# A change to a kernel

A Trainium2 kernel in raw Bass. Each change is traced through the code before it is run; then its result is given, and at the end why.

## The inputs

From the reference program:

~~~python
D_MODEL = 1024
BATCH = 1
SEQ = 512
DEPTH = 1
DEC_BATCH = 1
DEC_SEQ = 1024
PAST_LEN = 128
HEAD_DIM = 64
N_Q_A = 8
N_KV_A = 2
GROUP_A = N_Q_A // N_KV_A
N_HEADS_B = 8
WIDTH_A = N_Q_A * HEAD_DIM
WIDTH_B = N_HEADS_B * HEAD_DIM
MIX_WIDTH = WIDTH_A + WIDTH_B
KV_WIDTH_A = N_KV_A * HEAD_DIM
IN_PROJ_WIDTH = WIDTH_A + 2 * KV_WIDTH_A + 3 * WIDTH_B
Q_BLOCK = 128
GRID_W = 64
ROPE_AXIS_DIM = HEAD_DIM // 2
ROPE_THETA = 10000.0
NA_KH = 8
NA_KW = 16
D_FF = 2816
CONV_W = 3
PLE_DIM = 256
EPS = 1e-6
kernel_name = "hymba_gqa_natten_convffn_ple_encoder"
_drawn_inputs = setup_inputs
def setup_inputs(seed: int = 0) -> dict:
    key = jax.random.key(seed)
    ks = jax.random.split(key, 24)
    f32 = jnp.float32
    def nrm(k, shape, scale):
        return jax.random.normal(k, shape, f32) * scale
    def gain(k, shape):
        return 1.0 + 0.05 * jax.random.normal(k, shape, f32)
    return {
        "x_prompt": nrm(ks[0], (BATCH, SEQ, D_MODEL), 1.0),
        "x_sample": nrm(ks[1], (DEC_BATCH, DEC_SEQ, D_MODEL), 1.0),
        "p_prompt": nrm(ks[2], (DEPTH, BATCH, SEQ, PLE_DIM), 1.0),
        "p_sample": nrm(ks[3], (DEPTH, DEC_BATCH, DEC_SEQ, PLE_DIM), 1.0),
        "attn_norm": gain(ks[4], (DEPTH, D_MODEL)),
        "w_in": nrm(ks[5], (DEPTH, D_MODEL, IN_PROJ_WIDTH), D_MODEL ** -0.5),
        "q_norm_a": gain(ks[6], (DEPTH, HEAD_DIM)),
        "k_norm_a": gain(ks[7], (DEPTH, HEAD_DIM)),
        "rpb_b": nrm(ks[8], (DEPTH, N_HEADS_B, 2 * NA_KH - 1, 2 * NA_KW - 1), 0.1),
        "out_norm_a": gain(ks[9], (DEPTH, WIDTH_A)),
        "out_norm_b": gain(ks[10], (DEPTH, WIDTH_B)),
        "w_out": nrm(ks[11], (DEPTH, MIX_WIDTH, D_MODEL), MIX_WIDTH ** -0.5),
        "ffn_norm": gain(ks[12], (DEPTH, D_MODEL)),
        "w_up": nrm(ks[13], (DEPTH, D_MODEL, 2 * D_FF), D_MODEL ** -0.5),
        "conv_w": nrm(ks[14], (DEPTH, CONV_W, 2 * D_FF), CONV_W ** -0.5),
        "conv_b": nrm(ks[15], (DEPTH, 2 * D_FF), 0.02),
        "w_down": nrm(ks[16], (DEPTH, D_FF, D_MODEL), D_FF ** -0.5),
        "ple_norm": gain(ks[17], (DEPTH, D_MODEL)),
        "w_ple_gate": nrm(ks[18], (DEPTH, D_MODEL, D_MODEL), D_MODEL ** -0.5),
        "w_ple": nrm(ks[19], (DEPTH, PLE_DIM, D_MODEL), PLE_DIM ** -0.5),
        "final_norm": gain(ks[20], (D_MODEL,)),
    }
def setup_inputs(seed=0):
    import zlib
    import numpy as np
    out = dict(_drawn_inputs(seed))
    spreads = {}
    factors = {'conv_b': 4.965, 'ple_norm': 21.724}
    for name, (base, spread) in spreads.items():
        noise = np.random.default_rng([zlib.crc32(name.encode()), seed]).standard_normal(out[name].shape)
        drawn = base * np.exp(spread * noise) if base else spread * noise
        out[name] = __import__('jax').numpy.asarray(drawn.astype(out[name].dtype))
    for name, factor in factors.items():
        out[name] = (out[name] * factor).astype(out[name].dtype)
    return out
~~~

## The kernel

This version passes the check below. Parts that the changes do not touch are left out, as marked.

~~~python
from contextlib import ExitStack
import numpy as np
import concourse.bass as bass
from concourse import mybir
F32 = mybir.dt.float32
F32R = mybir.dt.float32r
ALU = mybir.AluOpType
ACT = mybir.ActivationFunctionType
AXX = mybir.AxisListType.X
P = 128
D = 1024
KT = D // P
TP, TS = 512, 1024
T = TP + TS
GT = 512
G = T // GT
# ... lines 17 to 19 left out
FF = 2816
NJ = FF // P
PLE = 256
EPS = 1e-6
GRID = 64
# ... lines 25 to 29 left out
N_OUT = 8
N_FF = 3 * NJ
N_PLE = 12
OUT0 = N_IN
FF0 = OUT0 + N_OUT
PLE0 = FF0 + N_FF
# ... lines 36 to 42 left out
NA_ROWS, NA_COLS, VROWS = 8, 16, 4
# ... lines 44 to 62 left out
def build(nc, a):
    ctx = ExitStack()
    with ctx:
# ... lines 66 to 68 left out
        KB = 1024
# ... lines 70 to 98 left out
        NH = c("NH", [KT, T], F32R)
        NL = c("NL", [KT, T], F32R)
# ... lines 101 to 104 left out
        H = c("H", [KT, T])
# ... lines 106 to 162 left out
        rstd_h = c("rstd_h", [T])
# ... lines 164 to 169 left out
        ca = c("ca", [T])
        cg = c("cg", [T])
# ... lines 172 to 176 left out
        acc_g = nc.alloc_sbuf_tensor_at("acc_g", [P, 2, GT], F32, offset=X0 + 6 * KB)
# ... lines 178 to 182 left out
        PH, PL = [PH0, PH1], [PL0, PL1]
        ps = ctx.enter_context(nc.psum_tensor("ps", [P, 8, GT], F32))
# ... lines 185 to 189 left out
        def cols(g, n=GT):
            return slice(g * n, (g + 1) * n)
# ... lines 192 to 196 left out
        w_done = sem("w_done")
# ... lines 198 to 216 left out
        def split_hi(act, n, slot, scaled):
            if scaled is None:
                act.wait_ge(w_ld[slot], landed(n, slot))
            else:
                act.wait_ge(w_sc, scaled)
            at_least(act, w_done, n - 1)
            nc.scalar.activation(WH[:, slot, :], raw[:, slot, :], ACT.Copy).then_inc(w_hi, 1)
        def split_lo(dve, n, slot):
            dve.wait_ge(w_hi, n + 1)
            nc.vector.tensor_tensor(WL[:, slot, :], raw[:, slot, :], WH[:, slot, :].bitcast(F32),
                                    ALU.subtract).then_inc(w_lo, 1)
# ... lines 228 to 231 left out
        def project(out, slot, g, ks=range(KT), first=True, last=True):
            for k in ks:
                mm = three_pass(out, WH[:, slot, cols(k, P)], WL[:, slot, cols(k, P)],
                                NH[:, k, cols(g)], NL[:, k, cols(g)], first and k == ks[0], last and k == ks[-1])
            return mm
        st_mm, st_std, st_r, st_bc, st_ok = (sem(f"st_{x}") for x in ("mm", "std", "r", "bc", "ok"))
# ... lines 238 to 244 left out
        def rms_std(act, call, n, bank):
            act.wait_ge(st_mm, call)
            nc.scalar.activation(tok_std[:, 0:n], ps[:, bank, 0:n], ACT.Sqrt, bias=eps[:, 0:1]).then_inc(st_std, 1)
        def rms_recip(dve, call, n):
            dve.wait_ge(st_std, call)
            nc.vector.reciprocal(tok_r[:, 0:n], tok_std[:, 0:n]).then_inc(st_r, 1)
        def rms_spread(pe, call, b, number, bank, free=None):
            pe.wait_ge(st_r, call)
            if free is not None:
                pe.wait_ge(st_ok, free)
# ... lines 255 to 258 left out
        def rms_row(act, number, bank, dst):
            act.wait_ge(st_bc, number)
            nc.scalar.activation(dst, ps[:, bank, :], ACT.Copy).then_inc(st_ok, 1)
# ... lines 262 to 284 left out
        def group_ready(eng, n, g):
            if g == 2:
                eng.wait_ge(w_done, n + 1)
# ... lines 288 to 291 left out
        def signal_group(mm, g):
            mm.then_inc(p_rdy if g < 2 else w_done, 1)
# ... lines 294 to 374 left out
        def s1_tensor(pe):
# ... lines 376 to 395 left out
            def first_body():
# ... lines 397 to 415 left out
                mm.then_inc(w_done, 1)
# ... lines 417 to 421 left out
                mm.then_inc(w_done, 1)
                sums(2)
                spread(2)
                pe.wait_ge(st_ok, G)
# ... lines 426 to 445 left out
        def s1_scalar(act):
# ... lines 447 to 452 left out
            nc.scalar.activation(warm[:], warm[:], ACT.Copy).then_inc(begun, 1)
# ... lines 454 to 457 left out
            def x_split(g):
                for k in range(KT):
                    act.wait_ge(x_ld[k], 16 * (g + 1))
                    nc.scalar.activation(NH[:, k, cols(g)], xst[:, k, :], ACT.Copy).then_inc(x_hi, 1)
# ... lines 462 to 497 left out
            def body(i):
# ... lines 499 to 516 left out
                if i == 3:
                    act.wait_ge(mk_ld, 16)
                    nc.scalar.activation(mask_r[:], mask_in[:], ACT.Copy).then_inc(mk_hi, 1)
# ... lines 520 to 533 left out
            nc.scalar.activation(blk_r[:], blk[:], ACT.Copy).then_inc(blk_ok, 1)
# ... lines 535 to 538 left out
        def s1_vector(dve):
            def x_low(g):
                for k in range(KT):
                    dve.wait_ge(x_hi, KT * g + k + 1)
                    nc.vector.tensor_tensor(NL[:, k, cols(g)], xst[:, k, :], NH[:, k, cols(g)].bitcast(F32),
                                            ALU.subtract).then_inc(x_lo, 1)
                    if g == 0:
                        for n in range(2):
                            first_part_ready(dve, k_hi, w_hi, n, k)
                            part = cols(k, P)
                            nc.vector.scalar_tensor_tensor(WL[:, n, part], raw[:, n, part], gains[:, 0, k:k + 1],
                                                           WH[:, n, part].bitcast(F32), ALU.mult,
                                                           ALU.subtract).then_inc(w_lo if k == KT - 1 else k_lo, 1)
# ... lines 552 to 555 left out
            def square_low(i, g):
                dve.wait_ge(q_sq, (i * 3 + g) * 2 + 2)
                nc.vector.tensor_tensor(qsl[:, g % 2, :], qsq[:, g % 2, :], qsh[:, g % 2, :].bitcast(F32), ALU.subtract).then_inc(q_low, 1)
# ... lines 559 to 565 left out
            def rotary(i, g):
# ... lines 567 to 577 left out
                nc.vector.tensor_tensor(oq[:, cols(g)], qt[:, 0, :], qt[:, 1, :], ALU.add).then_inc(q_fin, 1)
            def low_head(i, g):
                dve.wait_ge(h_hi, 3 * i + g + 1)
                nc.vector.scalar_tensor_tensor(oql[:, cols(g)], oq[:, cols(g)], -QSCALE if i < NA_TILES - 1 else 1.0,
                                               oqh[:, cols(g)].bitcast(F32), ALU.mult, ALU.subtract).then_inc(h_lo, 1)
            def low_plain(i, slot, g):
# ... lines 584 to 587 left out
                if PART[i, slot] == "q":
                    nc.vector.scalar_tensor_tensor(low, whole, -QSCALE, high.bitcast(F32), ALU.mult, ALU.subtract).then_inc(HALF_LO[slot], 1)
                else:
                    nc.vector.tensor_tensor(low, whole, high.bitcast(F32), ALU.subtract).then_inc(HALF_LO[slot], 1)
            def out_plain(i, g, slot):
# ... lines 593 to 595 left out
                bank = ps[:, 3 * slot + g, :]
                dst = (ob if slot else oa)[:, cols(g)]
                r = rstd[:, cols(g)]
                if PART[i, slot] == "q":
                    dst = dst.rearrange("p (t r c) -> p r t c", r=NA_ROWS, c=NA_COLS)
                    bank, r = (x.rearrange("p (r t c) -> p r t c", r=NA_ROWS, c=NA_COLS) for x in (bank, r))
                elif ROW[i, slot] > NA_TILES:
                    dst = dst.rearrange("p (b c r) -> p b r c", c=GRID, r=VROWS)
                    bank, r = (x.rearrange("p (b r c) -> p b r c", r=VROWS, c=GRID) for x in (bank, r))
                nc.vector.tensor_tensor(dst, bank, r, ALU.mult).then_inc(HALF_EV[slot], 1)
# ... lines 606 to 646 left out
            dve.wait_ge(st_ok, 1)
# ... lines 648 to 651 left out
            dve.wait_ge(st_ok, 2)
            out_a(0, 1)
            out_plain(0, 1, 1)
            dve.wait_ge(st_ok, 3)
# ... lines 656 to 742 left out
        def new_values(kind, p, m, after, values_b, mine=range(VBLOCKS)):
# ... lines 744 to 807 left out
        def s2_pool(pool):
# ... lines 809 to 825 left out
            def add(half, p, g):
# ... lines 827 to 829 left out
                nc.gpsimd.tensor_tensor(v, v, sqo[:], ALU.add).then_inc(o_acc, 1)
# ... lines 831 to 982 left out
        def s2_scalar(act):
            def values(p, s):
                act.wait_ge(t_rdy[0], fills("A", p, ("V", s)))
                nc.scalar.activation(VA[s][:, 0:6, :], value_src(0), ACT.Copy).then_inc(t_free[0], 1)
            def values_b(p, block):
                act.wait_ge(v_rdy, value_fills(p, block) + 1)
                dst, src = value_part(block)
                nc.scalar.activation(dst, src, ACT.Copy).then_inc(v_free, 1)
# ... lines 991 to 996 left out
            def turned(kind, p, m, b):
                _, w = window(kind, m)
                act.wait_ge(t_rdy[b], fills(kind, p, ("T", m)))
                if kind == "B":
                    nc.scalar.activation(turned_dst_b(m, w), turned_src(b, len(key_blocks(w))), ACT.Copy).then_inc(t_free[b], 1)
                else:
                    src = turned_src(b, len(split_blocks(w)[b]))
                    nc.scalar.activation(turned_dst(PA, m, w, b), src, ACT.Copy).then_inc(t_free[b], 1)
            def spread_copy(p, b):
                act.wait_ge(r_rdy, p * 6 + b + 1)
                nc.scalar.activation(rspread[:], ps[:, RBANK, 0:2 * P], ACT.Copy).then_inc(o_copy, 1)
            def out_copy(p, b):
# ... lines 1009 to 1011 left out
                nc.scalar.activation(osum[cols(s, DH), :], ps[DH:P, PVBANK, :], ACT.Copy).then_inc(o_copy, 1)
# ... lines 1013 to 1053 left out
        def s2_vector(dve):
# ... lines 1055 to 1087 left out
            def out(kind, p, b):
# ... lines 1089 to 1101 left out
                nc.vector.tensor_tensor(osum[rows, :], ps[0:DH, PVBANK, :], osum[rows, :], ALU.add).then_inc(o_sum, 1)
# ... lines 1103 to 1140 left out
        e_cen, e_tap, e_gl, e_mul, e_hi, e_lo, e_rdy, e_add, f_sq, f_acc, f_hi, f_lo = (
            sem(x) for x in ("e_cen", "e_tap", "e_gl", "e_mul", "e_hi", "e_lo", "e_rdy", "e_add", "f_sq", "f_acc", "f_hi", "f_lo"))
        p_ld, p_hi, p_lo = sem("p_ld"), sem("p_hi"), sem("p_lo")
        acc_zero3, pl_rdy, gt_rdy, g_t, g_sig, g_mul, g_up, g_sq, g_acc, y_dve, y_pool, y_act, warmed = (
            sem(x) for x in ("acc_zero3", "pl_rdy", "gt_rdy", "g_t", "g_sig", "g_mul", "g_up", "g_sq", "g_acc", "y_dve", "y_pool", "y_act", "warmed"))
        CALL4, ROW4 = G + 2, G + 6
        CALL5, ROW5 = CALL4 + G, ROW4 + G
        CALL6, ROW6 = CALL5 + G, ROW5 + G
        def group_sums(pe, call, acc, g, bank):
            if g:
                pe.wait_ge(st_std, call + g - 1)
            for j in range(4):
                mm = nc.tensor.matmul(ps[:, bank, 4 * g + j:4 * g + j + 1], acc[:, cols(j, P)], ones_d[:, 0:1], start=True, stop=True)
            mm.then_inc(st_mm, 1)
        def group_std(act, call, g, bank):
            act.wait_ge(st_mm, call + g)
            nc.scalar.activation(tok_std[:, 4 * g:4 * g + 4], ps[:, bank, 4 * g:4 * g + 4], ACT.Sqrt, bias=eps[:, 0:1]).then_inc(st_std, 1)
        def group_recip(dve, call, g):
            dve.wait_ge(st_std, call + g)
            nc.vector.reciprocal(tok_r[:, 4 * g:4 * g + 4], tok_std[:, 4 * g:4 * g + 4]).then_inc(st_r, 1)
        def s3_sync(sp):
            for k in range(KT):
                sp.wait_ge(oh_lo, (G - 1) * KT + k + 1)
                nc.sync.dma_start(H[:, k, :], a["xT"][cols(k, P), :]).then_inc(x_ld[k], 16)
# ... lines 1165 to 1167 left out
        def s3_pool(pool):
            pool.sem_inc(h_acc, 1)
            pool.wait_ge(pv_done, NPAIR * 6)
            nc.gpsimd.memset(rstd_h[:], 0.0).then_inc(acc_zero, 1)
            pool.wait_ge(acc_zero, 1)
            def body(i, last=False):
                for second in range(2):
                    if not last:
                        scale_weight(pool, i * 2 + (OUT0 + 2 + second), second, 1, None)
                    for g in range(G):
# ... lines 1178 to 1180 left out
                        nc.gpsimd.tensor_tensor(rstd_h[:, cols(g)], rstd_h[:, cols(g)], sqh[:, (3 * second + g) % 2, :],
                                                ALU.add).then_inc(h_acc, 1)
# ... lines 1183 to 1188 left out
        LAST_M = KT - 1
        LAST_C = LAST_M * G
        def last_out_ready(eng, g):
            if g < 2:
                eng.wait_ge(o_rdy, 2 * LAST_M + g + 1)
            else:
                eng.wait_ge(w_done, OUT0 + N_OUT)
        def s3_tensor(pe):
            def spread(n):
                rms_spread(pe, G + 1, ROWS_IN_TURN[n], G + n + 1, 7 - n % 2, G + n - 1 if n > 1 else None)
            def first_tile_out():
                pe.wait_ge(w_lo, OUT0 + 1)
                for g in range(G):
# ... lines 1202 to 1207 left out
                    mm.then_inc(o_rdy if g < 2 else w_done, 1)
# ... lines 1209 to 1214 left out
            def body(i, first=False):
                for second in range(2):
# ... lines 1217 to 1221 left out
                    for g in range(G):
# ... lines 1223 to 1226 left out
                        mm.then_inc(o_rdy if g < 2 else w_done, 1)
# ... lines 1228 to 1230 left out
        def s3_scalar(act):
            act.wait_ge(pv_done, NPAIR * 6)
            for g in range(G):
                act.wait_ge(o_done, NPAIR * 6 - (G - 1 - g) + O_FREE)
                for k in range(KT):
                    nc.scalar.activation(NH[:, k, cols(g)], H[:, k, cols(g)], ACT.Copy).then_inc(oh_hi, 1)
                if g == 0:
                    act.wait_ge(o_done, NPAIR * 6 + O_FREE)
                    act.wait_ge(o_acc, NPAIR * G - 1 + ACC_FREE_O)
                    nc.scalar.activation(sqo[:], H[:, NPAIR - 1, cols(G - 1)], ACT.Square).then_inc(o_sq, 1)
# ... lines 1241 to 1243 left out
            def squares(i, second):
                for g in range(G):
# ... lines 1246 to 1248 left out
                    src = H[:, bass.ds(i * 2 + second, 1), cols(g)].rearrange("p a n -> p (a n)")
                    nc.scalar.activation(sqh[:, (3 * second + g) % 2, :], src, ACT.Square).then_inc(h_sq, 1)
            def body(i):
                for second in range(2):
                    n = i * 2 + (OUT0 + second)
                    if not isinstance(i, int) or second:
                        split_hi(act, n + 1, 1 - second, n + 2)
# ... lines 1256 to 1260 left out
            split_hi(act, OUT0 + LAST_M, 1, OUT0 + LAST_M + 1)
            squares(i, 0)
            split_hi(act, FF0, 0, FF0 + 1)
            for g in range(G):
                last_out_ready(act, g)
                if g == 2:
                    split_hi(act, FF0 + 1, 1, FF0 + 2)
                for k in range(KT):
                    if k == LAST_M:
                        act.wait_ge(h_up, LAST_C + g + 1)
                        act.wait_ge(h_acc, LAST_C + g)
                        nc.scalar.activation(sqh[:, (3 + g) % 2, :], H[:, k, cols(g)], ACT.Square).then_inc(h_sq, 1)
                    nc.scalar.activation(NH[:, k, cols(g)], H[:, k, cols(g)], ACT.Copy).then_inc(n_hi, 1)
        def s3_vector(dve):
            for g in range(G):
                for k in range(KT):
                    dve.wait_ge(oh_hi, KT * g + k + 1)
                    nc.vector.tensor_tensor(NL[:, k, cols(g)], H[:, k, cols(g)], NH[:, k, cols(g)].bitcast(F32),
                                            ALU.subtract).then_inc(oh_lo, 1)
            rms_recip(dve, G + 1, 24)
            def merge(i, second, g):
                c = i * 6 + (3 * second + g)
                if isinstance(i, int) and i == 0 and second == 0:
                    dve.wait_ge(st_ok, G + 2 * (g + 1))
# ... lines 1285 to 1288 left out
                nc.vector.tensor_tensor(to[:, g % 2, 0, :], to[:, g % 2, 0, :], to[:, g % 2, 1, :],
                                        ALU.add).then_inc(r_t, 1)
# ... lines 1291 to 1293 left out
                h = H[:, bass.ds(i * 2 + second, 1), cols(g)].rearrange("p a n -> p (a n)")
                nc.vector.tensor_tensor(h, h, to[:, g % 2, 0, :], ALU.add).then_inc(h_up, 1)
            def body(i, seconds=(0, 1)):
                for second in seconds:
                    n = i * 2 + (OUT0 + second)
                    if not isinstance(i, int) or i or second:
                        split_lo(dve, n + 1, 1 - second)
                    for g in range(G):
                        if g < 2:
                            dve.wait_ge(o_rdy, i * 4 + (2 * second + g + 1))
                        else:
                            dve.wait_ge(w_done, n + 1)
# ... lines 1306 to 1313 left out
            split_lo(dve, FF0, 0)
            for g in range(G):
                last_out_ready(dve, g)
                merge(i, 1, g)
                for k in range(KT):
                    if (g, k) == (1, 4):
                        split_lo(dve, FF0 + 1, 1)
                    dve.wait_ge(n_hi, KT * g + k + 1)
                    nc.vector.tensor_tensor(NL[:, k, cols(g)], H[:, k, cols(g)], NH[:, k, cols(g)].bitcast(F32),
                                            ALU.subtract).then_inc(n_lo, 1)
        H_FREE = KT * G + 2
        DOWN_BANKS = [(6, 7, 1, 2, 0)[c % 5] for c in range(KT * G)]
        LAST_IN = [max(c for c in range(KT * G) if DOWN_BANKS[c] == bank) for bank in range(3)]
        NTILE = KT * G
        LAST_J = NJ - 1
# ... lines 1329 to 1334 stand in the diff
            with eng.Fori(0, (NJ - 2) // 2) as q:
                body(q * 2 + 1, 0)
                body(q * 2 + 2, 1)
        def s4_sync(sp):
            with sp.Fori(0, (N_FF - 2) // 2) as i:
                load_weight(sp, i * 2 + (FF0 + 2), 0)
                load_weight(sp, i * 2 + (FF0 + 3), 1)
            load_weight(sp, PLE0, 0)
            load_weight(sp, PLE0 + 1, 1)
            sp.wait_ge(u_done, 2 * NJ + 1)
            nc.sync.dma_start(rstd_h[:], a["pT"][0:P, :]).then_inc(p_ld, 16)
            sp.wait_ge(p_lo, 1)
            nc.sync.dma_start(rstd_h[:], a["pT"][P:2 * P, :]).then_inc(p_ld, 16)
        def s4_pool(pool):
            pool.sem_inc(h_add, H_FREE)
# ... lines 1350 to 1356 left out
            scale_weight(pool, PLE0 + 1, 1, 3, None)
            for g in range(G):
                for m in range(1, KT):
                    pool.wait_ge(f_sq, KT * g + m + 1)
                    if m == 1:
                        if g == 2:
                            pool.wait_ge(st_mm, CALL5)
                        ins = nc.gpsimd.tensor_tensor(acc_g[:, g % 2, :], sqe[0][:], sqe[1][:], ALU.add)
                    else:
                        pool.wait_ge(f_acc, (KT - 1) * g + m - 1)
                        ins = nc.gpsimd.tensor_tensor(acc_g[:, g % 2, :], acc_g[:, g % 2, :], sqe[m % 2][:], ALU.add)
                    ins.then_inc(f_acc, 1)
        def s4_tensor(pe):
            def norm_sums(g):
                pe.wait_ge(h_acc, LAST_C + g + 2)
                group_sums(pe, CALL4, rstd_h[:, cols(g)], g, 6)
            def norm_row(g):
                rms_spread(pe, CALL4 + g, g, ROW4 + g + 1, 7, ROW4 + g if g else None)
            for g in range(G):
                pe.wait_ge(n_lo, KT * (g + 1))
                for second in range(2):
                    bank = 3 * second + g
                    if g == 0:
                        pe.wait_ge(w_lo, FF0 + second + 1)
                    pe.wait_ge(r_free, 2 * LAST_C + bank + 1)
                    mm = project(ps[:, bank, :], second, g)
                    if g == G - 1:
                        mm.then_inc(w_done, 1)
# ... lines 1385 to 1392 left out
            def up(n, slot, bank, freed, added=None):
                pe.wait_ge(w_lo, n + 1)
                pe.wait_ge(u_done, freed)
                for g in range(G):
                    if added is not None:
                        pe.wait_ge(h_add, added * NTILE + (LAST_IN[g] + 1 + H_FREE))
                    mm = project(ps[:, bank + g, :], slot, g)
                mm.then_inc(w_done, 1)
            def down(n, slot, j):
                pe.wait_ge(w_lo, n + 1)
                pe.wait_ge(m_lo, j + 1)
                for c in range(NTILE):
                    m, g = divmod(c, G)
                    bank = DOWN_BANKS[c]
                    before = [x for x in range(c) if DOWN_BANKS[x] == bank]
                    if before or bank >= 6:
# ... lines 1409 to 1411 left out
                    mm = three_pass(ps[:, bank, :], WH[:, slot, cols(m, P)], WL[:, slot, cols(m, P)], MH[:, cols(g)],
                                    ML[:, cols(g)], True, True)
                    mm.then_inc(d_rdy if c < NTILE - 1 else w_done, 1)
            pe.wait_ge(st_ok, ROW4 + G)
# ... lines 1416 to 1424 left out
            pe.wait_ge(w_lo, WD_A + 1)
            pe.wait_ge(m_lo, LAST_J)
            pe.wait_ge(h_add, (LAST_J - 1) * NTILE + H_FREE)
            for g in range(G):
                for m in (range(KT) if g < 2 else [*range(1, KT), 0]):
                    bank = END_BANKS[m]
                    if g:
                        pe.wait_ge(e_add, KT * (g - 1) + m + 1)
                    elif bank < 6:
                        pe.wait_ge(u_done, 2 * LAST_J + (1 if bank < 3 else 2 if bank == 3 else 3))
                    if (g, m) == (2, 0):
                        pe.wait_ge(st_std, CALL5)
                    mm = three_pass(ps[:, bank, :], WH[:, 0, cols(m, P)], WL[:, 0, cols(m, P)], MH[:, cols(g)], ML[:, cols(g)],
                                    True, False)
                if g == G - 1:
                    mm.then_inc(w_done, 1)
                if g == 0:
                    pe.wait_ge(w_lo, WD_B + 1)
                pe.wait_ge(e_lo, 1 if g == 0 else 2)
                for m in range(KT):
                    mm = three_pass(ps[:, END_BANKS[m], :], WH[:, 1, cols(m, P)], WL[:, 1, cols(m, P)],
                                    NH[:, LAST_M, cols(g)], NL[:, LAST_M, cols(g)], False, True)
                    mm.then_inc(w_done if (g, m) == (G - 1, KT - 1) else e_rdy, 1)
                    if (g, m) == (1, 4):
                        pe.wait_ge(e_add, KT + 1)
                        pe.wait_ge(f_acc, KT - 1)
                        group_sums(pe, CALL5, acc_g[:, 0, :], 0, END_BANKS[0])
        def end_ready(eng, g, m):
            if (g, m) == (G - 1, KT - 1):
                eng.wait_ge(w_done, WD_B + 1)
            else:
                eng.wait_ge(e_rdy, KT * g + m + 1)
        def s4_scalar(act):
            for g in range(G):
                group_std(act, CALL4, g, 6)
            for g in range(G):
                rms_row(act, ROW4 + g + 1, 7, rstd_h[:, cols(g)])
            def centre(j, gate):
                act.wait_ge(u_done, j * 2 + 1 + gate)
                f = j + NJ * gate
                if gate:
# ... lines 1466 to 1468 left out
                nc.scalar.activation((cg if gate else ca)[:], u[:], ACT.Identity, bias=convb[:, bass.ds(f, 1)],
                                     scale=convw[:, bass.ds(f, 1), 1:2].rearrange("p a b -> p (a b)")).then_inc(c_ok, 1)
            def gate_out(j):
                centre(j, 1)
                act.wait_ge(tap, j * 8 + 8)
                nc.scalar.activation(cg[:], cg[:], ACT.Gelu_apprx_tanh).then_inc(gl_ok, 1)
                act.wait_ge(mul_ok, j + 2)
                act.wait_ge(w_done, first_tile(j + 1))
                nc.scalar.activation(MH[:], ca[:], ACT.Copy).then_inc(m_hi, 1)
            split_hi(act, FF0 + 2, 0, FF0 + 3)
            act.wait_ge(h_acc, NTILE + 1)
            centre(0, 0)
            def body(j, odd, last=False):
                n = first_tile(j)
                scaled = FF0 + 1 + j * 2
                split_hi(act, n + 1, 1 - odd, scaled + 1)
                gate_out(j - 1)
                split_hi(act, n + 2, odd, None)
                centre(j, 0)
                split_hi(act, n + 3, 1 - odd, None if last else scaled + 2)
            in_pairs(act, body)
            body(LAST_J, 0, True)
            f = LAST_J + NJ
            act.wait_ge(mul_ok, LAST_J + 1)
            for x, chunk in enumerate(CHUNKS):
# ... lines 1494 to 1521 stand in the diff
            def taps(j, gate, n):
                dve.wait_ge(w_done, n + 1)
                at_least(dve, tap, j * 8 + 4 * gate)
                nc.vector.tensor_tensor(u[:], flat(ps[:, 3 * gate:3 * gate + 3, :]), rstd_h[:], ALU.mult).then_inc(u_done, 1)
                dve.wait_ge(c_ok, j * 2 + 1 + gate)
                f = j + NJ * gate
                buf = cg if gate else ca
                t0 = j * 8 + 4 * gate
                for x, (w, to_, from_) in enumerate((
                        (0, slice(1, TP), slice(0, TP - 1)), (0, slice(TP + 1, T), slice(TP, T - 1)),
                        (2, slice(0, TP - 1), slice(1, TP)), (2, slice(TP, T - 1), slice(TP + 1, T)))):
                    if x > 1:
                        dve.wait_ge(tap, t0 + x - 1)
                    nc.vector.scalar_tensor_tensor(buf[:, to_], u[:, from_], convw[:, bass.ds(f, 1), w:w + 1].rearrange("p a b -> p (a b)"),
                                                   buf[:, to_], ALU.mult, ALU.add).then_inc(tap, 1)
            def gate_out(j, n):
                taps(j, 1, n)
                dve.wait_ge(gl_ok, j + 1)
                nc.vector.tensor_tensor(ca[:], ca[:], cg[:], ALU.mult).then_inc(mul_ok, 1)
                dve.wait_ge(m_hi, j + 1)
                nc.vector.tensor_tensor(ML[:], ca[:], MH[:].bitcast(F32), ALU.subtract).then_inc(m_lo, 1)
            def add_down(j, n, split_next):
                for c in range(NTILE):
# ... lines 1545 to 1547 left out
                    else:
                        dve.wait_ge(w_done, n + 1)
                    h = H[:, m, cols(g)]
                    nc.vector.tensor_tensor(h, h, ps[:, DOWN_BANKS[c], :], ALU.add).then_inc(h_add, 1)
                    if c == 3:
                        split_lo(dve, *split_next)
            dve.wait_ge(st_ok, ROW4 + G)
            dve.wait_ge(h_up, NTILE)
            split_lo(dve, FF0 + 2, 0)
            taps(0, 0, FF0)
            def front(j, odd):
                n = first_tile(j)
                split_lo(dve, n + 1, 1 - odd)
                if isinstance(j, int) and j == 1:
                    gate_out(0, FF0 + 1)
                else:
                    gate_out(j - 1, n - 2 if not isinstance(j, int) or j > 1 else FF0 + 1)
                split_lo(dve, n + 2, odd)
# ... lines 1566 to 1571 left out
            f = LAST_J + NJ
            dve.wait_ge(w_done, WD_A)
            dve.wait_ge(tap, LAST_J * 8 + 4)
            for x, chunk in enumerate(CHUNKS):
                nc.vector.tensor_tensor(u[:, chunk], flat(ps[:, 3:6, :])[:, chunk], rstd_h[:, chunk], ALU.mult).then_inc(u_done, 1)
            def end_tap(x, w):
                lo, hi = CHUNKS[x].start, CHUNKS[x].stop
                to_, from_ = (slice(lo + 1, hi), slice(lo, hi - 1)) if w == 0 else (slice(lo, hi - 1), slice(lo + 1, hi))
                if w == 0:
                    dve.wait_ge(e_cen, x + 1)
                else:
                    dve.wait_ge(e_tap, 2 * x + 1)
                nc.vector.scalar_tensor_tensor(cg[:, to_], u[:, from_], convw[:, f, w:w + 1], cg[:, to_], ALU.mult,
                                               ALU.add).then_inc(e_tap, 1)
            def end_mul(x):
                dve.wait_ge(e_gl, x + 1)
                nc.vector.tensor_tensor(ca[:, CHUNKS[x]], ca[:, CHUNKS[x]], cg[:, CHUNKS[x]], ALU.mult).then_inc(e_mul, 1)
            def end_low(x):
                dve.wait_ge(e_hi, x + 1)
                nc.vector.tensor_tensor(NL[:, LAST_M, CHUNKS[x]], ca[:, CHUNKS[x]], NH[:, LAST_M, CHUNKS[x]].bitcast(F32),
# ... lines 1592 to 1604 stand in the diff
            def rest(g, m):
# ... lines 1606 to 1626 stand in the diff
        SUM_BANK, ROW_BANKS = 0, (3, 1, 4)
        Y_DVE = (KT, 6, 6)
        def gate_ready(eng, q, x):
            s, g = UNITS[q][x]
            if g == G - 1:
                eng.wait_ge(w_done, PLE0 + 3 * q + 2 + s)
            else:
                eng.wait_ge(gt_rdy, 4 * q + sum(y[1] < G - 1 for y in UNITS[q][:x + 1]))
        def plane(q, x):
            s, g = UNITS[q][x]
            return 3 * s + g
        def s5_sync(sp):
            for n in range(PLE0 + 2, NW):
                load_weight(sp, n, n % 2)
            for g in range(G):
                for m in range(KT):
# ... lines 1643 to 1646 left out
                    nc.sync.dma_start(a["yT"][cols(m, P), cols(g)], H[:, m, cols(g)]).then_inc(stored, 16)
            sp.wait_ge(stored, 16 * KT * G)
        def s5_pool(pool):
            pool.wait_ge(st_mm, CALL5 + 2)
            nc.gpsimd.memset(acc_h[:], 0.0).then_inc(acc_zero3, 1)
            for n in range(PLE0 + 2, NW):
                if (n - PLE0) % 3:
                    scale_weight(pool, n, n % 2, 3, None)
            for g in range(1, G):
                pool.wait_ge(st_ok, ROW6 + g + 1)
                pool.wait_ge(y_act, KT * (g + 1) - sum(Y_DVE[:g + 1]))
                for m in range(Y_DVE[g], KT):
                    h = H[:, m, cols(g)]
                    nc.gpsimd.tensor_tensor(h, h, rstd_h[:, cols(g)], ALU.mult).then_inc(y_pool, 1)
        def s5_tensor(pe):
            def ple(q, c, ks):
                s, g = divmod(c, G)
                slot = (PLE0 + 3 * q) % 2
                for k in ks:
                    w = cols(2 * s + k, P)
                    mm = three_pass(ps[:, c, :], WH[:, slot, w], WL[:, slot, w], PH[k][:, cols(g)], PL[k][:, cols(g)], k == 0, k == 1)
                if k:
                    mm.then_inc(pl_rdy if c < 5 else w_done, 1)
            def gate(q, x, bank):
# ... lines 1671 to 1699 stand in the diff
                    for c in range(6):
                        pe.wait_ge(g_mul, 6 * (q - 1) + UNITS[q - 1].index(divmod(c, G)) + 1)
                        ple(q, c, (0, 1))
# ... lines 1703 to 1708 stand in the diff
                    if q == NQ - 1 and x in (3, 5):
                        g = (x - 3) // 2
                        rms_spread(pe, CALL6 + g, g, ROW6 + g + 1, ROW_BANKS[g])
            pe.wait_ge(g_acc, 6 * NQ)
            group_sums(pe, CALL6, acc_h[:, cols(2)], 2, SUM_BANK)
            rms_spread(pe, CALL6 + 2, 2, ROW6 + 3, ROW_BANKS[2])
        def s5_scalar(act):
            def row5(g):
                act.wait_ge(p_lo, 2)
                rms_row(act, ROW5 + g + 1, 5, rstd_h[:, cols(g)])
            def unit(q, x):
                u_ = 6 * q + x
                s, g = UNITS[q][x]
                act.wait_ge(g_t, u_ + 1)
                nc.scalar.activation(gate_t[:], gate_t[:], ACT.Sigmoid).then_inc(g_sig, 1)
                if u_ == 6 * NQ - 2:
                    group_std(act, CALL6, 1, SUM_BANK)
                if u_ == 6 * NQ - 1:
                    rms_row(act, ROW6 + 2, ROW_BANKS[1], rstd_h[:, cols(1)])
                act.wait_ge(g_up, u_ + 1)
                nc.scalar.activation(ps[:, 7 - x % 2, :], H[:, 2 * q + s, cols(g)], ACT.Square).then_inc(g_sq, 1)
                if u_ == 6 * NQ - 2:
                    nc.scalar.activation(warm[:], eps[:], ACT.Sigmoid).then_inc(warmed, 1)
# ... lines 1732 to 1741 stand in the diff
                n = PLE0 + 3 * q
                if q:
                    split_hi(act, n + 1, (n + 1) % 2, SCALED4 + 2 * q + 1)
                split_hi(act, n + 2, n % 2, SCALED4 + 2 * q + 2)
                for x in range(6):
                    unit(q, x)
                    if x == 2 and q < NQ - 1:
                        split_hi(act, n + 3, (n + 1) % 2, None)
                    if q == NQ - 1 and x == 2:
                        group_std(act, CALL6, 0, SUM_BANK)
                    if q == NQ - 1 and x == 3:
                        rms_row(act, ROW6 + 1, ROW_BANKS[0], rstd_h[:, cols(0)])
                    if q == NQ - 1 and x in (3, 5):
                        g = x // 2
                        for m in range(Y_DVE[g], KT):
                            nc.scalar.activation(H[:, m, cols(g)], H[:, m, cols(g)], ACT.Identity,
                                                 scale=final_g[:, m:m + 1]).then_inc(y_act, 1)
            act.wait_ge(warmed, 2)
            group_std(act, CALL6, 2, SUM_BANK)
            rms_row(act, ROW6 + 3, ROW_BANKS[2], rstd_h[:, cols(2)])
        def s5_vector(dve):
            def scaled(g, ms):
                for m in ms:
                    nc.vector.scalar_tensor_tensor(H[:, m, cols(g)], H[:, m, cols(g)], final_g[:, m:m + 1], rstd_h[:, cols(g)],
                                                   ALU.mult, ALU.mult).then_inc(y_dve, 1)
            def unit(q, x, early=None, late=None):
                u_ = 6 * q + x
                s, g = UNITS[q][x]
# ... lines 1770 to 1780 stand in the diff
                        dve.wait_ge(w_done, PLE0 + 3 * q + 1)
                    else:
                        dve.wait_ge(pl_rdy, 5)
                nc.vector.tensor_tensor(gate_t[:], gate_t[:], ps[:, c, :], ALU.mult).then_inc(g_mul, 1)
                dve.wait_ge(g_mul, u_ + 1)
                h = H[:, 2 * q + s, cols(g)]
# ... lines 1787 to 1799 stand in the diff
                    split_lo(dve, n + 1, (n + 1) % 2)
                if q == NQ - 1:
                    split_lo(dve, n + 2, n % 2)
                for x in range(6):
                    if q == 0 and x < G:
                        dve.wait_ge(st_ok, ROW5 + x + 1)
                    if q == NQ - 1 and x == 4:
                        dve.wait_ge(st_ok, ROW6 + 1)
                    if q == NQ - 1 and x == 4:
                        scaled(0, range(2))
                        unit(q, x, (0, [2]), (0, [3]))
                    elif q == NQ - 1 and x == 5:
                        scaled(0, range(4, 7))
# ... lines 1813 to 1818 stand in the diff
                        split_lo(dve, n + 3, (n + 1) % 2)
                    if q == NQ - 1 and x in (2, 4):
                        group_recip(dve, CALL6, x // 2 - 1)
            dve.wait_ge(st_ok, ROW6 + 2)
            scaled(1, range(2))
            group_recip(dve, CALL6, 2)
            scaled(1, range(2, Y_DVE[1]))
            dve.wait_ge(st_ok, ROW6 + 3)
            scaled(2, range(Y_DVE[2]))
        block = ctx.enter_context(nc.Block())
        @block.sync
        def _(sp):
            s1_sync(sp)
            end_stage(sp, 0)
            s2_sync(sp)
            s3_sync(sp)
# ... lines 1835 to 1957 left out
~~~

## The check

Each version is built for the chip and then run in the instruction-level simulator with its race detector on. The run must end, and the outputs must be finite and agree with the reference within bounds. A version can fail by a data race, a semaphore race, a deadlock, NaN or inf, wrong values, a read of memory that it has not written, or a refusal by the build. The simulator fills memory that was never written with NaN and refuses most reads of bytes that still belong to an earlier tile. The race detector takes semaphore waits and drains, with what follows from them, as order. Queue order serves between TensorE's matmuls and transposes, except in the row-tile case below; on another engine it does not order a compute instruction's write after an earlier compute instruction's read, whatever the distance. It also counts as data races, when nothing orders them, two engines on one PSUM bank and 32-partition quadrant, reads included; two matmuls from different row tiles of one tiling mode into one bank and quadrant; and two Pool instructions in which different Q7 cores both read or both write the same 16 partitions, the cores being counted from each operand's start partition. A wait on an engine's compute instruction covers its earlier compute instructions. Most reads of SBUF or PSUM bytes last written under another tensor's name are refused, padding included.

## Change 1, to the kernel above

~~~diff
--- before.py
+++ after.py
@@ -1329,6 +1329,7 @@
         WD_A, WD_B = PLE0 - 2, PLE0 - 1
         END_BANKS = [6, 7, 0, 1, 2, 3, 4, 5]
         CHUNKS = [slice(0, TP), slice(TP, T)]
+        SUM_BANK5 = 6
         def first_tile(j):
             return j * 3 + (FF0 - 1)
         def in_pairs(eng, body):
@@ -1494,28 +1495,40 @@
                 act.wait_ge(u_done, 2 * LAST_J + 2 + x)
                 nc.scalar.activation(cg[:, chunk], u[:, chunk], ACT.Identity, bias=convb[:, f:f + 1],
                                      scale=convw[:, f, 1:2]).then_inc(e_cen, 1)
-            for x, chunk in enumerate(CHUNKS):
-                act.wait_ge(e_tap, 2 * x + 2)
-                nc.scalar.activation(cg[:, chunk], cg[:, chunk], ACT.Gelu_apprx_tanh).then_inc(e_gl, 1)
+            def end_gelu(x):
+                act.wait_ge(e_tap, 2 + x * 2)
+                nc.scalar.activation(cg[:, CHUNKS[x]], cg[:, CHUNKS[x]], ACT.Gelu_apprx_tanh).then_inc(e_gl, 1)
+            def end_high(x):
                 act.wait_ge(e_mul, x + 1)
-                nc.scalar.activation(NH[:, LAST_M, chunk], ca[:, chunk], ACT.Copy).then_inc(e_hi, 1)
-            act.wait_ge(p_ld, 16)
-            act.wait_ge(e_lo, 2)
-            nc.scalar.activation(PH[0][:], rstd_h[:], ACT.Copy).then_inc(p_hi, 1)
+                nc.scalar.activation(NH[:, LAST_M, CHUNKS[x]], ca[:, CHUNKS[x]], ACT.Copy).then_inc(e_hi, 1)
+            end_gelu(0)
+            end_high(0)
+            end_gelu(1)
             for g in range(G):
                 for m in range(KT):
+                    if (g, m) == (0, 2):
+                        end_high(1)
+                    if (g, m) == (0, 5):
+                        act.wait_ge(p_ld, 16)
+                        act.wait_ge(e_lo, 2)
+                        nc.scalar.activation(PH[0][:], rstd_h[:], ACT.Copy).then_inc(p_hi, 1)
+                    if (g, m) == (1, 3):
+                        group_std(act, CALL5, 0, END_BANKS[0])
+                    if (g, m) == (1, 6):
+                        split_hi(act, PLE0, 0, None)
+                    if (g, m) == (1, 7):
+                        act.wait_ge(p_ld, 32)
+                        act.wait_ge(w_done, WD_A + 1)
+                        nc.scalar.activation(PH[1][:], rstd_h[:], ACT.Copy).then_inc(p_hi, 1)
+                    if (g, m) == (2, 2):
+                        split_hi(act, PLE0 + 1, 1, FF0 + 2 * NJ + 1)
+                    if (g, m) == (2, 5):
+                        group_std(act, CALL5, 1, SUM_BANK5)
                     act.wait_ge(e_add, KT * g + m + 1)
                     nc.scalar.activation(NH[:, m, cols(g)], H[:, m, cols(g)], ACT.Copy).then_inc(f_hi, 1)
                     used = (KT - 1) * g + (max(m - 2, 1) if m > 1 else m - 1)
                     at_least(act, f_acc, used)
                     nc.scalar.activation(sqe[m % 2][:], H[:, m, cols(g)], ACT.Square).then_inc(f_sq, 1)
-                    if (g, m) == (1, KT - 1):
-                        group_std(act, CALL5, 0, END_BANKS[0])
-                        split_hi(act, PLE0, 0, None)
-                    if g == 2 and m == 5:
-                        act.wait_ge(p_ld, 32)
-                        act.wait_ge(w_done, WD_A + 1)
-                        nc.scalar.activation(PH[1][:], rstd_h[:], ACT.Copy).then_inc(p_hi, 1)
         def s4_vector(dve):
             for g in range(G):
                 group_recip(dve, CALL4, g)
@@ -1592,13 +1605,11 @@
                                         ALU.subtract).then_inc(e_lo, 1)
             end_tap(0, 0)
             end_tap(0, 2)
-            split_lo(dve, WD_B, 1)
             end_tap(1, 0)
             end_mul(0)
+            split_lo(dve, WD_B, 1)
+            end_low(0)
             end_tap(1, 2)
-            end_low(0)
-            end_mul(1)
-            end_low(1)
             def p_low(k):
                 dve.wait_ge(p_hi, k + 1)
                 nc.vector.tensor_tensor(PL[k][:], rstd_h[:], PH[k][:].bitcast(F32), ALU.subtract).then_inc(p_lo, 1)
@@ -1606,21 +1617,36 @@
                 dve.wait_ge(f_hi, KT * g + m + 1)
                 nc.vector.tensor_tensor(NL[:, m, cols(g)], H[:, m, cols(g)], NH[:, m, cols(g)].bitcast(F32),
                                         ALU.subtract).then_inc(f_lo, 1)
-            for g in range(G):
-                for m in range(KT):
-                    end_ready(dve, g, m)
-                    h = H[:, m, cols(g)]
-                    nc.vector.tensor_tensor(h, h, ps[:, END_BANKS[m], :], ALU.add).then_inc(e_add, 1)
-                    if m:
-                        rest(g, m - 1)
-                    elif g:
-                        rest(g - 1, LAST_M)
-                    if g == 0 and m == 3:
-                        p_low(0)
-                    if (g, m) == (2, 1):
-                        split_lo(dve, PLE0, 0)
-            rest(G - 1, LAST_M)
-            p_low(1)
+            def added(g, m):
+                end_ready(dve, g, m)
+                h = H[:, m, cols(g)]
+                nc.vector.tensor_tensor(h, h, ps[:, END_BANKS[m], :], ALU.add).then_inc(e_add, 1)
+            for m in range(KT):
+                added(0, m)
+                if m == 1:
+                    end_mul(1)
+                if m == 4:
+                    end_low(1)
+            p_low(0)
+            rest(0, 0)
+            for m in range(KT):
+                added(1, m)
+                if m % 2:
+                    rest(0, 1 + m // 2)
+            group_recip(dve, CALL5, 0)
+            for m in range(KT):
+                added(2, m)
+                if m == 2:
+                    split_lo(dve, PLE0, 0)
+                if m == 5:
+                    p_low(1)
+            split_lo(dve, PLE0 + 1, 1)
+            for m in range(5, KT):
+                rest(0, m)
+            for m in range(KT):
+                rest(1, m)
+                if m == 3:
+                    group_recip(dve, CALL5, 1)
         NQ = KT // 2
         SCALED4 = FF0 + 2 * NJ
         UNITS = [[(s, g) for s in range(2) for g in range(G)]] * (NQ - 1) + [[(s, g) for g in range(G) for s in range(2)]]
@@ -1671,29 +1697,30 @@
                 s, g = UNITS[q][x]
                 n = PLE0 + 3 * q + 1 + s
                 pe.wait_ge(w_lo, n + 1)
-                project(ps[:, bank, :], n % 2, g).then_inc(gt_rdy if g < G - 1 else w_done, 1)
+                for k in range(KT):
+                    if q == 0 and s == 0:
+                        pe.wait_ge(f_lo, KT * g + k + 1)
+                    mm = project(ps[:, bank, :], n % 2, g, [k], k == 0, k == KT - 1)
+                mm.then_inc(gt_rdy if g < G - 1 else w_done, 1)
             pe.wait_ge(w_lo, PLE0 + 1)
             for c in range(5):
                 pe.wait_ge(e_add, KT * (G - 1) + c + 3)
                 ple(0, c, (0,))
             pe.wait_ge(e_add, KT * (G - 1) + 1)
             pe.wait_ge(f_acc, (KT - 1) * 2)
-            group_sums(pe, CALL5, acc_g[:, 1, :], 1, 6)
+            group_sums(pe, CALL5, acc_g[:, 1, :], 1, SUM_BANK5)
             pe.wait_ge(p_lo, 2)
             for c in range(5):
                 ple(0, c, (1,))
             pe.wait_ge(e_add, KT * G)
             rms_spread(pe, CALL5, 0, ROW5 + 1, 5)
-            pe.wait_ge(f_lo, KT)
             gate(0, 0, 7)
             pe.wait_ge(f_acc, (KT - 1) * 3)
-            group_sums(pe, CALL5, acc_g[:, 0, :], 2, 6)
+            group_sums(pe, CALL5, acc_g[:, 0, :], 2, SUM_BANK5)
             rms_spread(pe, CALL5 + 1, 1, ROW5 + 2, 5, ROW5 + 1)
+            pe.wait_ge(st_std, CALL5 + 2)
+            gate(0, 1, 6)
             rms_spread(pe, CALL5 + 2, 2, ROW5 + 3, 5, ROW5 + 2)
-            pe.wait_ge(st_ok, ROW5 + 3)
-            ple(0, 5, (0, 1))
-            pe.wait_ge(f_lo, KT * G)
-            gate(0, 1, 6)
             for q in range(NQ):
                 if q:
                     pe.wait_ge(w_lo, PLE0 + 3 * q + 1)
@@ -1703,6 +1730,9 @@
                 for x in range(2 if q == 0 else 0, 6):
                     pe.wait_ge(g_acc, 6 * q + x - 1)
                     gate(q, x, 7 - x % 2)
+                    if q == 0 and x == 2:
+                        pe.wait_ge(st_ok, ROW5 + 3)
+                        ple(0, 5, (0, 1))
                     if q == NQ - 1 and x in (2, 4):
                         pe.wait_ge(g_acc, 6 * q + x)
                         group_sums(pe, CALL6, acc_h[:, cols(x // 2 - 1)], x // 2 - 1, SUM_BANK)
@@ -1732,10 +1762,8 @@
                 if u_ == 6 * NQ - 1:
                     act.wait_ge(warmed, 1)
                     nc.scalar.activation(warm[:], eps[:], ACT.Sqrt).then_inc(warmed, 1)
-            split_hi(act, PLE0 + 1, 1, SCALED4 + 1)
-            group_std(act, CALL5, 1, 6)
             row5(0)
-            group_std(act, CALL5, 2, 6)
+            group_std(act, CALL5, 2, SUM_BANK5)
             row5(1)
             row5(2)
             for q in range(NQ):
@@ -1770,11 +1798,17 @@
                 c = plane(q, x)
                 bank = ps[:, 7 - x % 2, :]
                 gate_ready(dve, q, x)
-                if x:
+                if u_:
                     dve.wait_ge(g_up, u_)
+                else:
+                    dve.wait_ge(f_acc, (KT - 1) * G)
                 nc.vector.tensor_tensor(gate_t[:], bank, rstd_h[:, cols(g)], ALU.mult).then_inc(g_t, 1)
                 if early:
                     scaled(*early)
+                if u_ == 0:
+                    group_recip(dve, CALL5, 2)
+                    for m in range(3):
+                        rest(m)
                 dve.wait_ge(g_sig, u_ + 1)
                 if x == 0 or q == 0 and c == 5 or q == NQ - 1:
                     if c == 5 or q:
@@ -1787,13 +1821,15 @@
                 nc.vector.tensor_tensor(h, h, gate_t[:], ALU.add).then_inc(g_up, 1)
                 if late:
                     scaled(*late)
+                if u_ == 0:
+                    rest(3)
+                    dve.wait_ge(acc_zero3, 1)
                 dve.wait_ge(g_sq, u_ + 1)
                 nc.vector.tensor_tensor(acc_h[:, cols(g)], acc_h[:, cols(g)], bank, ALU.add).then_inc(g_acc, 1)
-            group_recip(dve, CALL5, 0)
-            split_lo(dve, PLE0 + 1, 1)
-            group_recip(dve, CALL5, 1)
-            group_recip(dve, CALL5, 2)
-            dve.wait_ge(acc_zero3, 1)
+            def rest(m):
+                dve.wait_ge(f_hi, KT * (G - 1) + m + 1)
+                nc.vector.tensor_tensor(NL[:, m, cols(G - 1)], H[:, m, cols(G - 1)], NH[:, m, cols(G - 1)].bitcast(F32),
+                                        ALU.subtract).then_inc(f_lo, 1)
             for q in range(NQ):
                 n = PLE0 + 3 * q
                 if q:
@@ -1813,6 +1849,9 @@
                         unit(q, x, (0, [7]))
                     else:
                         unit(q, x)
+                    if x == 0 and q == 0:
+                        for m in range(4, KT):
+                            rest(m)
                     if x == 0 and q < NQ - 1:
                         split_lo(dve, n + 2, n % 2)
                     if x == 2 and q < NQ - 1:
~~~

### Trace

1. The hunks, in order.
 - SUM_BANK5 = 6 names a PSUM bank.
 - s4_scalar: the end GELU and high copies are spread into the (g, m) loop. PH[0], PH[1], split_hi(PLE0), split_hi(PLE0+1) and two group_std calls move into it. Touched: cg, ca, NH, rstd_h, e_*, p_*, w_hi, st_std.
 - s4_vector: end_tap/end_mul/end_low are reordered. The adds, `rest` (NL, f_lo), p_low, split_lo and the recips of CALL5 groups 0 and 1 are re-sequenced.
 - s5_tensor: gate waits f_lo per k when q = 0 and s = 0. gate(0, 1, 6) is moved up behind st_std. The first `ple(0, 5, (0, 1))` moves from before the q loop to x == 2.
 - s5_scalar: split_hi(PLE0+1) and group_std(CALL5, 1) are removed from the head.
 - s5_vector: an f_acc wait is added in unit 0; group_recip(CALL5, 2), `rest` for group 2 and the acc_zero3 wait move into unit 0 and just behind it.

2. End of the FFN, ScalarE against VectorE. end_gelu(0) needs e_tap 2, which end_tap(0, 2) gives. end_high(0) needs e_mul 1, which end_mul(0) gives after e_gl 1. end_low(0) needs e_hi 1. end_gelu(1) needs e_tap 4, from end_tap(1, 2). ScalarE's end_high(1) stands at (0, 2) and needs e_mul 2. VectorE issues end_mul(1) after added(0, 1), so e_add 2 lets ScalarE through (0, 1) first. end_low(1), after added(0, 4), needs e_hi 2. This chain closes.

3. Does starting the squares before e_lo 2 disturb anything? Squares from (0, 0) now write sqe, and from f_sq 2 Pool writes acc_g, while ca and cg chunk 1 are still live. u is finished: end_tap(1, 2) precedes added(0, 0), and e_add 1 covers it. The addresses of sqe, X0, PH0 and PL0 stand in lines left out, so a clash with ca or cg can be neither shown nor excluded.

4. PLE input. At (0, 5) ScalarE waits `p_ld, 16` and e_lo 2, then copies PH[0]. p_low(0) follows added(0, 7) and raises p_lo to 1, which releases the second DMA into rstd_h after both readers. At (1, 7) PH[1] waits p_ld 32 and w_done WD_A + 1. The latter comes from PE's first loop of g = 2, needing e_add 16 and st_std CALL5. The std was issued at (1, 3) from PE's sums at (1, 4), which need f_acc 7 and e_add 9. VectorE reaches added(1, 7) needing only f_hi up to 5. No cycle.

5. Weights. split_hi(PLE0) at (1, 6) needs w_done PLE0 - 1 = WD_A + 1, as in step 4. split_hi(PLE0+1) at (2, 2) needs w_done PLE0 = WD_B + 1, raised by PE's last matmul of (2, 7). That second loop needs only e_lo 2, so ScalarE is released. VectorE's split_lo calls wait w_hi PLE0 + 1 and PLE0 + 2, in that order.

6. group_std(CALL5, 1) at (2, 5) needs PE's second sums. PE needs w_lo PLE0 + 1 (after added(2, 2)), e_add 23 and f_acc 14. f_acc 14 needs f_sq 16 from ScalarE's (1, 7), already past. VectorE's p_low(1) at m = 5 needs p_hi 2, also past. Bank 6 is free after e_add 17, so this closes too.

7. f_lo order: rest(0, 0), (0, 1..4), (0, 5..7), then (1, 0..7), then group 2 in stage 5. The count equals KT*g + m + 1 throughout, so the per-k waits in gate name the right tile.

8. H written by unit 0. `dve.wait_ge(f_acc, (KT - 1) * G)` gives 21, so all ScalarE squares and preceding NH copies are done. VectorE's own reads are covered by `dve.wait_ge(g_mul, u_ + 1)` before the add. That is sound.

9. Head of s5_tensor. gate(0, 0, 7) needs f_lo 8. The third sums need f_acc 21 and st_std CALL5 + 1. The second spread needs row5(0). Then st_std CALL5 + 2 comes from ScalarE between row5(0) and row5(1), and gate(0, 1, 6) needs f_lo 16. The third spread needs st_r CALL5 + 2, which VectorE gives in unit 0 straight after g_t. ScalarE passes row5(2) afterwards. So far PE enters the q loop with w_done = PLE0, since the gates for g = 0 and g = 1 raise gt_rdy.

10. What now raises w_done beyond PLE0? `mm.then_inc(pl_rdy if c < 5 else w_done, 1)` makes ple(0, 5) one source; a gate with g = G - 1 is the other, the first being x = 2, since UNITS[0][2] is (0, 2). Both now sit in the x loop at x = 2, behind `pe.wait_ge(g_acc, 6 * q + x - 1)`, that is g_acc >= 1. Previously ple(0, 5) stood ahead of the loop.

11. Who waits for that value? ScalarE, after row5(2), enters q = 0 with n = PLE0 and issues `split_hi(act, n + 2, n % 2, SCALED4 + 2 * q + 2)` before `for x in range(6): unit(q, x)`. Inside split_hi, `at_least(act, w_done, n - 1)` with tile PLE0 + 2 is w_done >= PLE0 + 1. This is the release of the slot that ple(0, 5) still reads.

12. Can g_acc reach 1 without ScalarE's unit 0? VectorE's unit 0 issues g_t, recip(2), rest(0..2), then `dve.wait_ge(g_sig, u_ + 1)`, g_sig >= 1. The only producer is the Sigmoid in ScalarE's unit(0, 0), queued behind the split_hi of step 11. g_acc is raised only at the end of VectorE's unit. The loop is therefore:
 - ScalarE waits for w_done PLE0 + 1;
 - PE would raise it at x = 2, but waits for g_acc 1;
 - VectorE would raise g_acc, but waits for g_sig 1;
 - ScalarE would raise g_sig after the wait it is stuck on.

13. Could an earlier increment satisfy it? Value check at the boundary: WD_B = PLE0 - 1, and its tile ends with w_done at WD_B + 1 = PLE0, as end_ready confirms. VectorE's wait `PLE0 + 3 * q + 1` for c == 5 agrees that PLE0 + 1 belongs to the PLE tile. In the new order gate(0, 2) would supply that count one step before ple(0, 5), but it stands behind the same g_acc wait. No other printed increment reaches w_done here, so the loop stays closed.

14. Weighing. The re-sequenced stage 4 holds in every count traced, with the hidden addresses in step 3 as the only open place. The cycle of step 12 is met on every schedule, at the first unit of stage 5, because each engine's queue is in order. The forecast is a run that stops with ScalarE, PE and VectorE waiting on each other.

Verdict before the run: it deadlocks (chance of passing: 3 in 100).

### Result

The version deadlocked.

~~~text
DeadlockException: Deadlock detected!
simulate(): machine quiescent with 19 timeline(s) still parked — deadlock:
  core 0 I-10683: parked on SemWait { wait: SyncWait { sync_type: semaphore, id: 231, ant_name: Some("g_sig"), wait_mode: sem_ge_imm, wait_value: Some(1), wait_reg: None }, receive_overhead_ns: 11 }
  core 0 I-1101: parked on SemWait { wait: SyncWait { sync_type: semaphore, id: 101, ant_name: Some("w_ld0"), wait_mode: sem_ge_imm, wait_value: Some(784), wait_reg: None }, receive_overhead_ns: 35 }
  core 0 I-5735: parked on SemWait { wait: SyncWait { sync_type: semaphore, id: 235, ant_name: Some("g_acc"), wait_mode: sem_ge_imm, wait_value: Some(1), wait_reg: None }, receive_overhead_ns: 12 }
  core 0 I-651: parked on SemWait { wait: SyncWait { sync_type: semaphore, id: 105, ant_name: Some("w_lo"), wait_mode: sem_ge_imm, wait_value: Some(95), wait_reg: None }, receive_overhead_ns: 0 }
  core 0 I-8182: parked on SemWait { wait: SyncWait { sync_type: semaphore, id: 106, ant_name: Some("w_done"), wait_mode: sem_ge_imm, wait_value: Some(93), wait_reg: None }, receive_overhead_ns: 8 }
[cut]
~~~

## Trying a fix

Steps 11 to 13 found this fault. In the cut message, w_done 93 is PLE0 + 1 in ScalarE's split_hi, g_sig 1 is VectorE's wait and g_acc 1 PE's. The repair must supply w_done PLE0 + 1 before g_acc 1, from ple(0, 5), the slot's last reader.

~~~diff
--- before.py
+++ after.py
@@ -1722,4 +1722,6 @@
             gate(0, 1, 6)
             rms_spread(pe, CALL5 + 2, 2, ROW5 + 3, 5, ROW5 + 2)
+            pe.wait_ge(st_ok, ROW5 + 3)
+            ple(0, 5, (0, 1))
             for q in range(NQ):
                 if q:
@@ -1731,7 +1733,4 @@
                     pe.wait_ge(g_acc, 6 * q + x - 1)
                     gate(q, x, 7 - x % 2)
-                    if q == 0 and x == 2:
-                        pe.wait_ge(st_ok, ROW5 + 3)
-                        ple(0, 5, (0, 1))
                     if q == NQ - 1 and x in (2, 4):
                         pe.wait_ge(g_acc, 6 * q + x)
~~~

ScalarE's row5(2) comes before its blocked split_hi, so st_ok ROW5 + 3 arrives and ple(0, 5) raises w_done to PLE0 + 1. The Sigmoid then follows, and gate(0, 2) gives PLE0 + 2 as gate_ready expects. The early gate(0, 1, 6) stays. The remaining risk is a race that the stop hid, above all between the early squares and buffers whose addresses are left out. Stage 4 ran through, which makes that less likely. Chance of passing: 86 in 100.

The patched version passed the check.

The pass confirms that the ring is gone and exposes no second fault; the patched version was not run on a chip. The patch cures the fault, and `gate(0, 1, 6)` stays early. It gives up issuing `gate(0, 2, 7)` ahead of the wait for `st_ok` ROW5 + 3. "must supply w_done PLE0 + 1 before g_acc 1" is too strong: moving the split behind `unit(0, 0)` would also open the ring. That move alone would not be a sound repair: `gate(0, 2, 7)` would then raise `w_done` to PLE0 + 1 ahead of `ple(0, 5, (0, 1))`, and the split could overwrite the slot that the latter still has to read. Reading 93 as PLE0 + 1 rests on the left-out N_IN.

## Why change 1 failed

The deciding rule, from the code, is that an engine's queue stops at its wait, so nothing behind it can satisfy that wait. Before the change `ple(0, 5, (0, 1))` stood ahead of the loop and needed only `st_ok` ROW5 + 3, which ScalarE gives before the split. A chip would hang too: the Trainium skill's page on debugging hangs names an unsatisfiable set of semaphore waits as a cause.

The trace in hindsight. Steps 11 and 12 decided it, and step 13 rightly excluded another source of the count.

Step 1 overstates what moves into the (g, m) loop of s4_scalar: of the end GELU and high copies only `end_high(1)` enters it, while `end_gelu(0)`, `end_high(0)` and `end_gelu(1)` stay ahead of it. The `PH[1]` copy, `split_hi(act, PLE0, 0, None)` and `group_std(act, CALL5, 0, END_BANKS[0])` already stood in that loop and only change place. Step 2 uses the right order, so nothing rests on this.

Step 4 is false in "needing only f_hi up to 5": before `added(1, 7)` the rests issued are (0, 0) to (0, 3), so `f_hi` 4; the fifth, `rest(0, 4)`, comes after it. VectorE also needs `p_hi` 1 for `p_low(0)` and the `e_rdy` counts. No cycle follows from this.

Step 3 left the addresses of sqe, PH0 and PL0 open; the patched version keeps the early squares and passes, which settles that for the simulator. Step 11 uses `at_least`, whose body is left out, but the parked `w_done` wait agrees with its reading.

To carry over. When a matmul that raises a shared completion count is moved behind a new wait, follow each engine waiting for that count and check that the new wait does not depend on work queued behind it; check also which increment now supplies the count.
